# A change to a kernel

A Trainium2 kernel in Tile. Each change is traced through the code before it is run; then its result is given, and at the end why.

## The inputs

From the reference program:

~~~python
D_MODEL = 1024
BATCH = 1
SEQ = 256
DEPTH = 2
N_MIXERS = 2
A_CONFIGS = ((128, 1), (512, 4), (2048, 16))
A_GROUPS = len(A_CONFIGS)
A_HEADS = 16
A_HEAD_DIM = D_MODEL // A_HEADS
A_WIDTH = A_HEADS * A_HEAD_DIM
N_BUCKETS = 32
MAX_DISTANCE = 2048
B_HEADS = 4
B_DK = D_MODEL // 2 // B_HEADS
B_DV = D_MODEL // B_HEADS
B_QK = B_HEADS * B_DK
B_V = B_HEADS * B_DV
B_GATE_RANK = 16
B_TAU = 16.0
B_CHUNK = 64
B_IN = 2 * B_QK + B_V + B_GATE_RANK + B_V
D_FF = 2816
CONV_W = 3
EPS = 1e-6
NEG_INF = -1e30
N_A = (DEPTH + 1) // 2
N_B = DEPTH // 2
kernel_name = "hybrid_dilated_gla_convffn"
_drawn_inputs = setup_inputs
def setup_inputs(seed: int = 0) -> dict:
    key = jax.random.key(seed)
    ks = jax.random.split(key, 24)
    f32 = jnp.float32
    nrm = lambda k, shape, s: jax.random.normal(k, shape, f32) * s
    D = D_MODEL
    return {
        "x": nrm(ks[0], (BATCH, SEQ, D), 1.0),
        "c": nrm(ks[1], (BATCH, D), 1.0),
        "w_in_a": nrm(ks[2], (N_A, D, A_GROUPS * 3 * A_WIDTH), D ** -0.5),
        "w_out_a": nrm(ks[3], (N_A, A_WIDTH, D), A_WIDTH ** -0.5),
        "rel_bias": nrm(ks[4], (N_BUCKETS, A_GROUPS * A_HEADS), 0.5),
        "w_in_b": nrm(ks[5], (N_B, D, B_IN), D ** -0.5),
        "w_gate_b": nrm(ks[6], (N_B, B_GATE_RANK, B_QK), B_GATE_RANK ** -0.5),
        "b_gate_b": nrm(ks[7], (N_B, B_QK), 0.1),
        "gnorm_b": 1.0 + nrm(ks[8], (N_B, B_DV), 0.02),
        "w_out_b": nrm(ks[9], (N_B, B_V, D), B_V ** -0.5),
        "norm_mix": 1.0 + nrm(ks[10], (DEPTH, D), 0.02),
        "norm_ffn": 1.0 + nrm(ks[11], (DEPTH, D), 0.02),
        "w_ada": nrm(ks[12], (DEPTH, D, 6 * D), 0.5 * D ** -0.5),
        "b_ada": nrm(ks[13], (DEPTH, 6 * D), 0.02),
        "w_up": nrm(ks[14], (DEPTH, D, 2 * D_FF), D ** -0.5),
        "conv_w": nrm(ks[15], (DEPTH, CONV_W, 2 * D_FF), CONV_W ** -0.5),
        "conv_b": nrm(ks[16], (DEPTH, 2 * D_FF), 0.02),
        "w_down": nrm(ks[17], (DEPTH, D_FF, D), D_FF ** -0.5),
        "norm_final": 1.0 + nrm(ks[18], (D,), 0.02),
    }
def setup_inputs(seed=0):
    import zlib
    import numpy as np
    out = dict(_drawn_inputs(seed))
    spreads = {}
    factors = {'b_gate_b': 6.001,
     'gnorm_b': 8.0,
     'norm_mix': 6.756,
     'norm_ffn': 6.659,
     'conv_b': 6.834,
     'norm_final': 2.894}
    for name, (base, spread) in spreads.items():
        noise = np.random.default_rng([zlib.crc32(name.encode()), seed]).standard_normal(out[name].shape)
        drawn = base * np.exp(spread * noise) if base else spread * noise
        out[name] = __import__('jax').numpy.asarray(drawn.astype(out[name].dtype))
    for name, factor in factors.items():
        out[name] = (out[name] * factor).astype(out[name].dtype)
    return out
~~~

## The kernel

This version passes the check below. Parts that the changes do not touch are left out, as marked.

~~~python
import math
from contextlib import ExitStack, contextmanager
import numpy as np
import concourse.bass as bass
import concourse.tile as tile
from concourse import mybir
from concourse.masks import make_identity
from concourse._compat import with_exitstack
F32 = mybir.dt.float32
EXP_LN = "natural_log_exp_and_others"
F32R = mybir.dt.float32r
U32 = mybir.dt.uint32
AF = mybir.ActivationFunctionType
ALU = mybir.AluOpType
P = 128
D = 1024
T = 256
KT = D // P
E = 64
NPAIR = 8
NG = 3
FF = 2816
NFF = FF // P
NH_B = 4
CH = 64
EPS = 1e-6
NEG = -1e30
CONFIGS = ((128, 1), (512, 4), (2048, 16))
N_BUCKETS = 32
MAX_DISTANCE = 2048
ROWS = ((0, 512), (2, 128), (1, 128))
NROW = 768
KEYS = T + 2 * CH
C_BADA = 0
C_NMIX = C_BADA + 96
C_NFFN = C_NMIX + 16
C_NFIN = C_NFFN + 16
C_BG = C_NFIN + 8
C_GN = C_BG + 4
C_CW = C_GN + 2
C_CB = C_CW + 2 * 3 * 44
C_END = C_CB + 2 * 44
ADA_ORDER = [x for kt in range(KT) for x in ((0, kt), (1, kt))]
# ... lines 44 to 47 left out
def trunk(ctx: ExitStack, tc: tile.TileContext, I, out):
    nc = tc.nc
    PSUM = bass.MemoryType.PSUM
    const = ctx.enter_context(tc.tile_pool(name="const", bufs=1))
    state = ctx.enter_context(tc.tile_pool(name="state", bufs=1))
    wraw = ctx.enter_context(tc.tile_pool(name="wraw", bufs=4))
    wspl = ctx.enter_context(tc.tile_pool(name="wspl", bufs=3))
    tmp = ctx.enter_context(tc.tile_pool(name="tmp", bufs=3))
    psum = ctx.enter_context(tc.tile_pool(name="psum", bufs=2, space=PSUM))
    dram = ctx.enter_context(tc.tile_pool(name="dram", bufs=1, space=bass.MemoryType.DRAM))
    cycle = iter("pstspsts" * 1000)
    def bank(name="ps", tag=None):
        tag = tag or next(cycle)
        return psum.tile([P, 512], F32, tag=tag, name=name, bufs={"p": 2, "s": 4, "t": 2}[tag])
    mm = nc.tensor.matmul
    def exp_ln_after(last):
        with tc.issue_after(last.ins):
            nc.scalar.preload_act_table_set(EXP_LN)
    c_row = wspl.tile([P, 2048], F32, tag="whi", name="c_row")
    nc.scalar.dma_start(c_row[:1, :D], I["c"])
    c_col = const.tile([P, 2 * KT], F32, name="c_col")
    nc.scalar.dma_start(c_col, I["c_col"])
    x_all = state.tile([P, KT, T], F32, name="x_all")
# ... lines 71 to 73 left out
    small = const.tile([P, C_END], F32, name="small")
    nc.scalar.dma_start(small[:, :C_CW], I["small"][:, :C_CW])
    tab = const.tile([33, 48], F32, name="tab")
    nc.scalar.dma_start(tab[:32, :], I["rel_bias"])
    nc.vector.memset(tab[32:33, :], 1.0)
    oh = wspl.tile([P, 2048], F32, tag="whi", name="oh")
    nc.scalar.dma_start(oh[:33, :NROW], I["onehot"])
    def col(at):
        return small[:, at : at + 1]
    ones_d = const.tile([P, P], F32, name="ones_d")
    nc.vector.memset(ones_d, 1.0 / D)
    eps = const.tile([P, 1], F32, name="eps")
    nc.vector.memset(eps, EPS)
    ident = const.tile([P, P], F32, name="ident")
    make_identity(nc, ident)
    one_b = const.tile([P, 32], F32, name="one_b")
    def scale_terms(sub):
        at = C_BADA + 24 * sub + 8
        b = small[:, at : at + 96].rearrange("p (l k) -> p l k", l=2)[:, :, 0:KT]
        g = small[:, (C_NMIX, C_NFFN)[sub] :][:, 0:16].rearrange("p (l k) -> p l k", l=2)
        return nc.vector.scalar_tensor_tensor(one_b[:, 16 * sub : 16 * sub + 16].rearrange("p (l k) -> p l k", l=2), b, 1.0, g,
                                              op0=ALU.add, op1=ALU.mult)
    def keep_warm(n):
        ps = bank("warm")
        for i in range(n):
            mm(ps[:, :P], ones_d, ones_d, start=True, stop=True)
    keep_warm(4)
    silu_c = const.tile([P, 2 * KT], F32, name="silu_c")
    nc.scalar.activation(silu_c, c_col, AF.Silu)
    c_bc = const.tile([P, D], F32, name="c_bc")
    for n in range(2):
        ps = bank("cb", "t")
        last_c = mm(ps, ones_d[:1, :], c_row[:1, 512 * n : 512 * n + 512], start=True, stop=True)
        silu = nc.scalar.activation(c_bc[:, 512 * n : 512 * n + 512], ps, AF.Silu, scale=float(D))
    mod, last_mod = {}, [None]
    def ada_chunk(l, n, dmas=1):
        raw = wraw.tile([P, 2048], F32, tag="raw", name="ada_raw")
# ... lines 111 to 118 left out
        for s in range(2):
            piece, kt = ADA_ORDER[2 * n + s]
            if (l, n) == (0, 0):
                dot = ps[:, 2 * s : 2 * s + 1]
            else:
                dot = tmp.tile([P, 1], F32, tag="dot", name="dot", bufs=4)
# ... lines 125 to 128 left out
            m = state.tile([P, 1], F32, tag=f"mod{l}{piece}{kt}", name="mod")
            b = col(C_BADA + 48 * l + 8 * piece + kt)
            if piece in (1, 4):
                g = col((C_NMIX if piece == 1 else C_NFFN) + 8 * l + kt)
                b1 = (16 if piece == 4 else 0) + 8 * l + kt
                last = nc.scalar.activation(m, dot, AF.Identity, scale=g, bias=one_b[:, b1 : b1 + 1])
            else:
                last = nc.scalar.activation(m, dot, AF.Identity, bias=b)
            mod[l, piece, kt] = m
        return last
    last_load, copied, last_lo = [None], [None], [None]
    def split(src, n, dmas=1, after=((), ()), late=(), low=()):
        raw = wraw.tile([P, 2048], F32, tag="raw", name="raw")
        for i in range(dmas):
            c = slice(n * i // dmas, n * (i + 1) // dmas)
            last_load[0] = nc.sync.dma_start(raw[:, c], src[:, c])
        hi = wspl.tile([P, 2048], F32R, tag="whi", name="whi")
        lo = wspl.tile([P, 2048], F32R, tag="wlo", name="wlo")
        for i in range(0, n, n // 2):
            c = slice(i, i + n // 2)
            with behind(*after[i > 0]):
                copied[0] = nc.scalar.copy(hi[:, c], raw[:, c])
        for i in range(0, n, n // 2):
            c = slice(i, i + n // 2)
            with behind(*(late if i else low)):
                last_lo[0] = nc.vector.tensor_tensor(lo[:, c], raw[:, c], hi[:, c].bitcast(F32), op=ALU.subtract)
        return hi, lo
    def mm3(ps, a, b, start, stop):
        mm(ps, a[0], b[0], start=start, stop=False)
        mm(ps, a[0], b[1], start=False, stop=False)
        return mm(ps, a[1], b[0], start=False, stop=stop)
    def hpart(name, dt, n=KT):
        return [state.tile([P, T], dt, tag=f"{name}{k}", name=name) for k in range(n)]
    norm_ops = []
    def rstd_of(squares, n=D, tag=None):
        ps = bank("ms", tag)
        for i, sq in enumerate(squares):
            a = mm(ps[:, :T], ones_d, sq, start=(i == 0), stop=(i == len(squares) - 1))
        ln = tmp.tile([P, T], F32, tag="ln", name="ln", bufs=2)
        nc.scalar.activation(ln, ps[:, :T], AF.Ln, bias=eps[:, 0:1], scale=D / n)
        r = tmp.tile([P, T], F32, tag="rstd", name="rstd", bufs=2)
        norm_ops[:] = a, nc.scalar.activation(r, ln, AF.Exp, scale=-0.5)
        return r
    sums = {}
    def add_square(kt):
        sq = tmp.tile([P, T], F32, tag="sq", name="sq")
        i = nc.scalar.activation(sq, x[kt], AF.Square)
        def add(part, other):
            acc = tmp.tile([P, T], F32, tag="sqacc", name="sqacc")
            last_sum[:] = [(nc.gpsimd if kt < 3 else nc.vector).tensor_tensor(acc, sums[part], other, op=ALU.add)]
            sums[part] = acc
        part = 2 if kt < 3 else kt // 7
        if kt in (0, 3, 7):
# ... lines 182 to 189 left out
    def shift(pool, columns):
        pad = pool.tile([P, columns], F32, tag=f"pad{len(pads)}", name="pad")
        pads.append(pad)
# ... lines 193 to 196 left out
    def by_residue(ap):
        return ap.rearrange("p (i r) -> p r i", r=4)
    def in_order(ap):
        return ap.rearrange("p (r i) -> p i r", r=4)
    def grouped(ap):
        return ap.rearrange("p (r i) -> p r i", r=4)
    def as_tokens(ap):
        return ap.rearrange("p (i r) -> p i r", r=4)
    chain = {}
    squared = [None, None]
    @contextmanager
    def behind(*those):
        with ExitStack() as st:
            for i in those:
                st.enter_context(tc.issue_after(i.ins))
            yield
    def normed(l, sub, r, kt):
        xr = tmp.tile([P, T], F32, tag="xr", name="xr")
        a, sh = mod[l, 3 * sub + 1, kt], mod[l, 3 * sub, kt]
        nc.vector.scalar_tensor_tensor(xr, x[kt], a[:, 0:1], r, op0=ALU.mult, op1=ALU.mult)
        hi, lo = h_hi[kt][:, :], h_lo[kt][:, :]
        i = nc.scalar.activation(hi, xr, AF.Identity, bias=sh[:, 0:1])
        j = nc.vector.scalar_tensor_tensor(
            lo, xr, sh[:, 0:1], hi.bitcast(F32), op0=ALU.add, op1=ALU.subtract
        )
        chain[kt] = chain[7] = i, j
        return h_hi[kt], h_lo[kt]
    early_x = [state.tile([P, T + 16], F32, tag=f"ex{k}", name="early_x") for k in range(KT)]
    last_x, last_sum = [None, None], []
    def shift_columns(l, sub):
        with behind(*chain[7]):
            for kt in range(KT):
                nc.scalar.copy(early_x[kt][:, T : T + 1], mod[l, 3 * sub, kt])
    sixth = [None]
    def scale(l, sub, kt):
        i = nc.scalar.mul(early_x[kt][:, 0:T], x[kt], mod[l, 3 * sub + 1, kt][:, 0:1])
        if kt == 5:
            sixth[:1] = [i]
    def load_early(src):
        early = wraw.tile([P, 2048], F32, tag="raw", name="raw")
        nc.sync.dma_start(early[:, 0 : KT * P], src[:, 0 : KT * P])
        return early
    def all_normed(l, sub, tag, early):
        ps = bank("early", tag)
        def products(tiles):
            for kt in tiles:
                mm(ps[:, 0 : T + 1], early[:, P * kt : P * kt + P], early_x[kt][:, 0 : T + 1],
                   start=(kt == 0), stop=(kt == KT - 1))
# ... lines 245 to 248 left out
        def whole(out):
            dot = tmp.tile([P, 1], F32, tag="dot", name="dot", bufs=4)
            nc.scalar.copy(dot, ps[:, T : T + 1])
            nc.vector.tensor_tensor(out, ps[:, 0:T], r, op=ALU.mult)
            nc.scalar.activation(out, out, AF.Identity, bias=dot[:, 0:1])
            return out
        return [normed(l, sub, r, kt) for kt in range(KT)], whole
    def residual(l, sub, kt, ps):
        g = mod[l, 3 * sub + 2, kt]
        with behind(*(last_sum if kt == 7 else ())):
            i = last_x[kt // 7] = nc.vector.scalar_tensor_tensor(x[kt], ps, g[:, 0:1], x[kt], op0=ALU.mult, op1=ALU.add)
        if kt < 6:
            squared[1] = i
    def parts(w, at, n=P):
        return w[0][:, at : at + n], w[1][:, at : at + n]
    rows_d = dram.tile([16, NROW], F32, name="rows_d")
    at_pool = tc.tile_pool(name="att", bufs=2)
    att = at_pool.__enter__()
    shift(att, 24)
    rows = att.tile([16, NROW], F32, tag="pt", name="rows")
    def load_bias(u):
        r, both = rows_d[:, :], []
        for hh in range(2):
            b = att.tile([P, KEYS + 2], F32, tag=f"bias{hh}", name="bias")
            at = r.offset + (2 * u + hh) * NROW
            for odd in range(2):
                own = slice(CH * odd, CH * odd + CH)
                nc.sync.dma_start(b[own, 2 * CH :], bass.AP(r.tensor, at + odd, [[4, CH], [1, T + 2]]))
                nc.sync.dma_start(b[own, 0 : 2 * CH].rearrange("p (g x) -> p g x", g=2),
                                  bass.AP(r.tensor, at + 512, [[1, CH], [P, 2], [1, CH]]))
            both.append(b[:, :])
        return both
    sq = wspl.tile([P, 2048], F32, tag="wlo", name="sq").rearrange("p (k t) -> p k t", k=KT)
# ... lines 282 to 292 left out
    r = rstd_of([sq[:, i, :] for i in (0, 4, 5, 6, 7)])
    with behind(norm_ops[1]):
        term = ada_chunk(0, 0, dmas=2)
    rows_ps, at = [], 0
    with behind(norm_ops[0], last_mod[0]):
        keep_warm(3)
        for i, (g, n) in enumerate(ROWS):
            c = slice(at, at + n)
            ps = bank("rows", "tts"[i])[:16, 0:n]
            rows_ps.append((ps, c))
            mm(ps, tab[:, 16 * g : 16 * g + 16], oh[:33, c], start=True, stop=True)
            at += n
    w0, h = [], []
    n0 = 15 * P
    halves0 = (slice(0, n0 // 2), slice(n0 // 2, n0))
    before_dots, cast = (), ()
    for kt in range(KT):
        if kt:
            with behind(*before_dots):
                term = ada_chunk(0, kt, dmas=2 if kt == 1 else 1)
        a, sh = mod[0, 1, kt], mod[0, 0, kt]
        xr = tmp.tile([P, T], F32, tag="xr", name="xr")
        hhi, hlo = h_hi[kt][:, :], h_lo[kt][:, :]
        last_dve = nc.vector.scalar_tensor_tensor(xr, x[kt], a[:, 0:1], r, op0=ALU.mult, op1=ALU.mult)
        raw = wraw.tile([P, 2048], F32, tag="raw", name="raw")
        for c in halves0 if kt < 2 else (slice(0, n0),):
            last_load[0] = nc.sync.dma_start(raw[:, c], I["w0"][kt][:, c])
        whi = wspl.tile([P, 2048], F32R, tag="whi", name="whi")
        wlo = wspl.tile([P, 2048], F32R, tag="wlo", name="wlo")
        with behind(*((term,) if kt < 3 else ()), *cast):
            cast = nc.scalar.copy(whi[:, halves0[0]], raw[:, halves0[0]])
        with behind(*((cast,) if kt < 3 else ())):
            last_hhi = nc.scalar.activation(hhi, xr, AF.Identity, bias=sh[:, 0:1])
        with behind(*((last_hhi,) if kt < 3 else ())):
            cast = (nc.scalar.copy(whi[:, halves0[1]], raw[:, halves0[1]]),)
        for i in range(3):
            with behind(last_dve):
                if i == 1:
                    last_dve = nc.vector.scalar_tensor_tensor(hlo, xr, sh[:, 0:1], hhi.bitcast(F32), op0=ALU.add, op1=ALU.subtract)
                    chain[kt] = chain[7] = last_hhi, last_dve
                else:
                    c = halves0[i // 2]
                    last_dve = nc.vector.tensor_tensor(wlo[:, c], raw[:, c], whi[:, c].bitcast(F32), op=ALU.subtract)
        before_dots = (last_dve,)
        h.append((h_hi[kt], h_lo[kt]))
        w0.append((whi, wlo))
        if kt == 0:
            with behind(*cast):
                for ps, c in rows_ps:
                    nc.scalar.copy(rows[:, c], ps)
        if kt == 1:
            scale_terms(1)
    with tc.issue_after(last_load[0].ins):
        nc.sync.dma_start(rows_d, rows)
        nc.sync.dma_start(small[:, C_CW:], I["small"][:, C_CW:])
    o_hi, o_lo = [], []
    rest = [(0, n) for n in range(8, 24)] + [(1, n) for n in range(24)]
    def next_ada():
        if rest:
            ada_chunk(*rest.pop(0))
    heads = [slice(E * hh, E * hh + E) for hh in range(2)]
    def scores(q, k):
        s = [bank("s", "s") for _ in range(4)]
        for h in range(2):
            n = T + 2 * h
            for i, (a, b) in enumerate(((0, 0), (1, 0), (0, 1))):
                for hh, e in enumerate(heads):
                    last = mm(s[2 * h + hh][:, 0:n], q[0][a][e, P * h : P * h + P], k[0][b][e, 0:n], start=(i == 0), stop=(i == 2))
        own_keys = [(h, g, hh, odd) for h in range(2) for g in (1, 2) for hh, odd in ((0, 0), (1, 1), (0, 1), (1, 0))]
        with behind(last):
            for h, g, hh, odd in own_keys:
                at = T + 2 * h + CH * (g - 1)
                e, to = heads[hh], slice(CH * odd, CH * odd + CH)
                own = slice(P * h + CH * odd, P * h + CH * odd + CH)
                last = mm(s[2 * h + hh][to, at : at + CH], q[g][e, own], k[g][e, own], start=True, stop=True)
        return s, last
    def maxima(s, bias):
        m = tmp.tile([P, 16], F32, tag="m", name="m")
        prob = [att.tile([P, KEYS + 2], F32, tag="prob", name="prob", bufs=6) for _ in range(4)]
        for i in range(4):
            h, b = i // 2, bias[i % 2]
            n = KEYS + 2 * h
            back = bass.AP(b.tensor, b.offset + n - 1, [b.ap[0], [-1, n]])
            nc.vector.tensor_tensor_reduce(
                prob[i][:, 0:n], s[i][:, 0:n], back,
                op0=ALU.add, op1=ALU.max, scale=1.0, scalar=-3e38, accum_out=m[:, i : i + 1],
            )
        return prob, m
    def probabilities(prob, m):
        normed_p = []
        for h in range(2):
            rs, n = slice(2 * h, 2 * h + 2), KEYS + 2 * h
            nc.vector.tensor_scalar(m[:, 4:8][:, rs], m[:, 0:4][:, rs], -1.0, None, op0=ALU.mult)
            for i in (2 * h, 2 * h + 1):
                c = prob[i][:, 0:n]
                nc.scalar.activation(c, c, AF.Exp, bias=m[:, 4 + i : 5 + i], accum_out=m[:, 8 + i : 9 + i])
            nc.vector.reciprocal(m[:, 12:16][:, rs], m[:, 8:12][:, rs])
            for i in (2 * h, 2 * h + 1):
                f = m[:, 12 + i : 13 + i]
                pn = att.tile([P, KEYS], F32, tag="pn", name="pn", bufs=4)
                nc.vector.tensor_scalar(grouped(pn[:, 0:T]), by_residue(prob[i][:, 0:T]), f, None, op0=ALU.mult)
                nc.vector.tensor_scalar(pn[:, T:KEYS], prob[i][:, T + 2 * h : n], f, None, op0=ALU.mult)
                normed_p.append(pn)
        return normed_p, att.tile([P, 4, KEYS], F32, tag="pt", name="pt")
    def turn(tiles, normed_p, pt):
        for i in tiles:
            t = bank("t", "ttss"[i])
            for j in range(3):
                c = slice(P * j, P * j + P)
                last = nc.tensor.transpose(t[:, c], normed_p[i][:, c], ident)
            (nc.vector.tensor_copy if i % 2 else nc.scalar.copy)(pt[:, i, :], t[:, 0:KEYS])
        return last
    def outputs(u, v, pt):
        po = bank("po", "t")
        for n in range(2):
            for hh, e in ((1, heads[1]), (0, heads[0])):
                mm(po[e, :T].rearrange("p (a b) -> p a b", a=2), v[n][:, e], pt[:, hh::2, P * n : P * n + P], start=(n == 0), stop=False)
        for r in range(4):
            for hh, e in enumerate(heads):
                at = P * (r % 2) + P + E * hh
                last = mm(po[e, CH * r : CH * r + CH], v[r // 2][:, at : at + E],
                   pt[:, r // 2 * 2 + hh, T + CH * (r % 2) : T + CH * (r % 2) + CH], start=False, stop=(r == 3))
        hi = att.tile([P, T], F32R, tag=f"ohi{u}", name="ohi", bufs=1)
        lo = att.tile([P, T], F32R, tag=f"olo{u}", name="olo", bufs=1)
        src, hv, lv = in_order(po[:, :T]), as_tokens(hi), as_tokens(lo)
        nc.scalar.copy(hv, src)
        nc.vector.tensor_tensor(lv, src, hv.bitcast(F32), op=ALU.subtract)
        o_hi.append(hi)
        o_lo.append(lo)
        return last
    last_q = [None]
    def evacuate(q, k, g, pq, pk):
        if g:
            last_q[0] = nc.scalar.mul(q[g], pq, 0.125)
            return nc.vector.tensor_copy(k[g], pk)
        qh, ql = q[0]
        nc.scalar.mul(qh, pq, 0.125)
        nc.vector.scalar_tensor_tensor(ql, pq, 0.125, qh.bitcast(F32), op0=ALU.mult, op1=ALU.subtract)
        pk = in_order(pk)
        kh, kl = (as_tokens(z[:, 0:T]) for z in k[0])
        nc.scalar.copy(kh, pk)
        return nc.vector.tensor_tensor(kl, pk, kh.bitcast(F32), op=ALU.subtract)
    def by_group(v, pv, copy):
        top, low = slice(0, CH), slice(CH, P)
        copy(v[top, 0 : 2 * P], pv[top, 0 : 2 * P])
        copy(v[low, :].rearrange("p (g x) -> p g x", g=3)[:, ::2, :], pv[low, 0 : 3 * P].rearrange("p (g x) -> p g x", g=3)[:, ::2, :])
        copy(v[low, P : 2 * P], pv[top, 2 * P : 3 * P])
        copy(v[top, 2 * P : 3 * P], pv[low, P : 2 * P])
    def new_qk():
        q = [[att.tile([P, T], F32R, tag=f"q0{i}", name="q") for i in range(2)]]
        k = [[att.tile([P, T + 2], F32R, tag=f"k0{i}", name="k") for i in range(2)]]
        for z in k[0]:
            nc.gpsimd.memset(z[:, T:].bitcast(F32), 0.0)
        for g in (1, 2):
            q.append(att.tile([P, T], F32, tag=f"q{g}", name="q"))
            k.append(att.tile([P, T], F32, tag=f"k{g}", name="k"))
        return q, k
    def values(u, half, pv):
        with behind(*chain[7]):
            w = split(I["wv"][u - 1, half], 1536)
        for k4 in range(4):
            kt = 4 * half + k4
            wv = parts(w, 384 * k4, 384)
            for t in range(2):
                ht = [y[:, P * t : P * t + P] for y in h[kt]]
                end = mm3(pv[t][:, :384], ht, wv, kt == 0, kt == KT - 1)
        return end
    def queries(u, g, q, k, tag="p", after=()):
        w = split(I["wqk"][u - 2, g], 2048, after=(after, after))
        pqk = bank("pqk", tag)
        pq, pk = pqk[:, :T], pqk[:, T:]
        for kt in range(KT):
            s, e = kt == 0, kt == KT - 1
            mm3(pq, parts(w, 2 * P * kt), h[kt], s, False)
            end = mm3(pk, parts(w, 2 * P * kt + P), h[kt], False, e)
            if kt == 3:
                middle = end
        with behind(evacuate(q, k, g, pq, pk)):
            next_ada()
        return middle, end
    def by_groups(pv, other=nc.scalar.copy):
        v = [att.tile([P, NG * P], F32, tag=f"v{t}", name="v") for t in range(2)]
        for n in range(2):
            by_group(v[n], pv[n], (nc.scalar.copy, other)[n])
        return v
    def bias_of(u):
        with tc.issue_after(last_load[0].ins):
            return load_bias(u)
    b0 = [bank("pqk", tg) for tg in "ssspp"]
    pqk0 = [b[:, T * i : T * i + T] for b in b0[:3] for i in range(2)]
    pv = b0[3:]
    b1 = [bank("pqk", tg) for tg in "stt"]
    pqk1 = [b[:, T * i : T * i + T] for b in b1 for i in range(2)]
    for kt in range(KT):
        whi, wlo = w0[kt]
        hhi, hlo = h[kt]
        for part, (w, y) in enumerate(((whi, hhi), (whi, hlo), (wlo, hhi))):
            s, e = part == kt == 0, part == 2 and kt == KT - 1
            for piece in ((1, 0, 2) if kt == KT - 1 else range(3)):
                if piece == 1:
                    for t in range(2):
                        mm(pv[t][:, : NG * P], y[:, P * t : P * t + P], w[:, 6 * P : 9 * P], start=s, stop=e)
                    continue
                at, ps = ((0, pqk0), None, (9 * P, pqk1))[piece]
                for i in range(2 * NG):
                    mm(ps[i], w[:, at + P * i : at + P * i + P], y, start=s and i % 2 == 0, stop=e and i % 2 == 1)
    qk0, qk1 = new_qk(), new_qk()
    v = by_groups(pv, nc.vector.tensor_copy)
    for qk, pqk, g in ((qk0, pqk0, 0), (qk1, pqk1, 0), (qk0, pqk0, 1), (qk0, pqk0, 2), (qk1, pqk1, 1), (qk1, pqk1, 2)):
        evacuate(*qk, g, pqk[2 * g], pqk[2 * g + 1])
    pv = [bank("pv", "p") for _ in range(2)]
    end = values(1, 0, pv)
    bias = bias_of(0)
    with behind(end):
        s, last = scores(*qk0)
    with behind(last):
        values(1, 1, pv)
    v0, v = v, by_groups(pv)
    before = probabilities(*maxima(s, bias))
    qk = new_qk()
    with behind(last):
        end = queries(2, 0, *qk, tag="t", after=last_q)
    bias1 = bias_of(1)
    with behind(end[1]):
        s, last = scores(*qk1)
    raised = maxima(s, bias1)
    for u in range(2, NPAIR):
        if u > 2:
            bias = bias_of(u)
            qk = new_qk()
            with behind(last):
                queries(u, 0, *qk)
        with behind(last):
            middle, end = queries(u, 1, *qk)
        if u == 2:
            bias = bias_of(u)
            with tc.issue_after(last_load[0].ins):
                nc.sync.dma_start(x_all, I["xT"])
        with behind(middle):
            turn((0, 1), *before)
        with behind(end):
            turned = turn((2, 3), *before)
        if u == 2:
            turned_pt, before = before[1], probabilities(*raised)
        middle, end = queries(u, 2, *qk)
        if u == 2:
            with behind(end):
                outputs(0, v0, turned_pt)
                turn((0, 1), *before)
        pv = [bank("pv", "p") for _ in range(2)]
        end = values(u, 0, pv)
        if u == 2:
            with behind(end):
                turned = turn((2, 3), *before)
        if u < NPAIR - 1:
            end = values(u, 1, pv)
        with behind(end, turned):
            s, last = scores(*qk)
        with behind(last):
            last = outputs(u - 1, v, before[1])
        if u == NPAIR - 1:
            with behind(last):
                values(u, 1, pv)
        v = by_groups(pv)
        before = probabilities(*maxima(s, bias))
    def between(n, kt):
        if (n, kt) == (0, 3):
            turn((0, 1), *before)
        elif (n, kt) == (0, 6):
            turn((2, 3), *before)
        elif (n, kt) == (1, 3):
            outputs(NPAIR - 1, v, before[1])
    def project(src, o_of, l, sub, between=None):
        ends = []
        shift_columns(l, 1)
        def tile_of(n):
            ps = [bank("py", ("sppt" if between else "ppst")[n])] * 2
            if n == 3:
                ps[1] = bank("py", "s")
            return split(src[n], 2048), ps
        def products(n, w, ps, order):
            for kt, i in order:
                with behind(*(ends[n - 2 :][:1] if (n, kt) == (2, 2) else ())):
                    e = mm3(ps[i][:, T * i : T * i + T], parts(w, 2 * P * kt + P * i), o_of(kt),
                            kt == 0 and (n == 3 or i == 0), kt == KT - 1 and (n == 3 or i == 1))
                if between and i == 1 and n < 2:
                    with behind(e):
                        between(n, kt)
            return e
        def leave(n, ps):
            for i in range(2):
                residual(l, sub, 2 * n + i, ps[i][:, T * i : T * i + T])
                add_square(2 * n + i)
                scale(l, 1, 2 * n + i)
        order = [(kt, i) for kt in range(KT) for i in range(2)]
        first = []
        if between:
            first = [tile_of(n) for n in range(2)]
            for n in range(2):
                products(n, *first[n], order[:-2])
        for n in range(4):
            w, ps = first[n] if n < len(first) else tile_of(n)
            if n == 3:
                order.sort(key=lambda x: x[1])
            ends.append(products(n, w, ps, order[-2:] if n < len(first) else order))
            if n == 3:
                early = load_early(I["w_up"][l, 0])
            leave(n, ps)
            if n < len(first):
                next_ada()
        return early
    early = project(I["w_out_a"], lambda kt: (o_hi[kt], o_lo[kt]), 0, 0, between)
    at_pool.__exit__(None, None, None)
    last_pd = [None]
    def ffn(l, early):
        w_early = [split(I["w_up"][l, 0][:, KT * P :], KT * P)]
        with behind(*sixth):
            w_early.append(split(I["w_up"][l, 1], 2048, late=last_x[1:]))
        h, whole = all_normed(l, 1, "s", early)
        with tc.tile_pool(name=f"ffn{l}", bufs=2) as pool:
            shift(pool, 16)
            g_hi = [pool.tile([P, T], F32R, tag=f"ghi{i}", name="ghi", bufs=1) for i in range(NFF)]
            g_lo = [pool.tile([P, T], F32R, tag=f"glo{i}", name="glo", bufs=1) for i in range(NFF)]
            shift(pool, 8)
            level = {kt: [pool.tile([P, T], F32R, tag=f"lv{kt}{s}", name="lv", bufs=1) for s in range(2)] for kt in (6, 7)}
            for i in range(NFF):
                if i == 1:
                    with behind(*chain[7]):
                        for kt in level:
                            for s in range(2):
                                nc.scalar.copy(level[kt][s], h[kt][s])
                if i == 0:
                    pab, pab1 = bank("pab", "t"), bank("pab")
                    for kt in range(KT):
                        mm3(pab[:, :T], parts(w_early[0], P * kt), h[kt], kt == 0, kt == KT - 1)
                        for s in range(2):
                            mm3(pab1[:, T * s : T * s + T], parts(w_early[1], 2 * P * kt + P * s), h[kt],
                                kt == 0 and s == 0, kt == KT - 1 and s == 1)
                    with behind(*chain[5]):
                        pu = [whole(pool.tile([P, T], F32, tag="u", name="u")), pab[:, :T]]
                elif i == 1:
                    pu = [pab1[:, :T], pab1[:, T:]]
                else:
                    with behind(*(chain[5], chain[7])[min(i - 2, 1)]):
                        w = split(I["w_up"][l, i], 2048)
                    pab = bank("pab")
                    pu = [pab[:, :T], pab[:, T:]]
                    for kt in range(KT):
                        hk = level.get(kt, h[kt]) if i in (2, 12) else h[kt]
                        for s in range(2):
                            mm3(pu[s], parts(w, 2 * P * kt + P * s), hk, kt == 0 and s == 0, kt == KT - 1 and s == 1)
                ab = []
                for s in range(2):
                    f = i + NFF * s
                    cw = [col(C_CW + 132 * l + 44 * j + f) for j in range(3)]
                    r = pool.tile([P, T], F32, tag=f"r{s}", name="r")
                    u = pu[s]
                    nc.scalar.activation(r, u[:, :T], AF.Identity, scale=cw[2], bias=col(C_CB + 44 * l + f))
                    nc.vector.scalar_tensor_tensor(r[:, 1:T], u[:, 0 : T - 1], cw[1], r[:, 1:T],
                                                   op0=ALU.mult, op1=ALU.add)
                    nc.vector.scalar_tensor_tensor(r[:, 2:T], u[:, 0 : T - 2], cw[0], r[:, 2:T],
                                                   op0=ALU.mult, op1=ALU.add)
                    ab.append(r)
                sa = pool.tile([P, T], F32, tag="sa", name="sa")
                silu = nc.scalar.activation(sa, ab[0], AF.Silu)
                g32 = pool.tile([P, T], F32, tag="g32", name="g32")
                nc.vector.tensor_tensor(g32, sa, ab[1], op=ALU.mult)
                nc.scalar.copy(g_hi[i], g32)
                last_g = nc.vector.tensor_tensor(g_lo[i], g32, g_hi[i].bitcast(F32), op=ALU.subtract)
                if l == 0 and i % 5 == 4 and i < 20:
                    with behind(*chain[7]):
                        next_ada()
            exp_ln_after(silu)
            if l == 0:
                shift_columns(1, 0)
            for f2 in range(0, KT, 2):
                pd = [bank("pd") for _ in range(2)]
                if l == 1:
                    next_ada()
                for half, f in ((0, 0), (0, 1), (1, 0), (1, 1)):
                    w = split(I["w_down"][l, f2 + f, half], 11 * P)
                    for j in range(11):
                        i = 11 * half + j
                        last_pd[0] = mm3(pd[f][:, :T], parts(w, P * j), (g_hi[i], g_lo[i]), i == 0, i == NFF - 1)
                early = load_early(I["w_qk_b"][0]) if (l, f2) == (0, 6) else None
                for f in range(2):
                    residual(l, 1, f2 + f, pd[f][:, :T])
# ... lines 680 to 682 left out
                    if l == 1 and f2 + f < KT - 1:
                        nc.scalar.mul(x[f2 + f], x[f2 + f], col(C_NFIN + f2 + f))
                    if l == 0 and f2 < 6:
                        with behind(last_g):
                            next_ada()
        return early
    early = ffn(0, early)
    gl_pool = tc.tile_pool(name="gla", bufs=1)
    gla = gl_pool.__enter__()
    def gt(shape, name, dt=F32, bufs=1, tag=None):
        return gla.tile(shape, dt, tag=tag or name, name=name, bufs=bufs)
# ... lines 694 to 696 left out
    nbg = gt([P, NH_B], "nbg")
    nc.vector.tensor_scalar(nbg, small[:, C_BG : C_BG + 4], -1.0, None, op0=ALU.mult)
    PARTS = ((0, 1), (1, NH_B - 1))
    keep = gt([P, (NH_B - 1) * T], "keep", tag="D1")
    nc.gpsimd.memset(keep, 1.0)
    nc.gpsimd.memset(keep.rearrange("p (n c) -> p n c", c=CH)[:, :, 0:1], 0.0)
    with behind(*sixth):
        w_first = split(I["w_v_b"][0], 2048, late=last_x[1:])
    h, whole = all_normed(1, 0, "t", early)
    early_q = gt([P, T], "early_q")
# ... lines 707 to 711 left out
    def log_gates():
        with behind(*chain[5]):
            w_gl = split(I["w_glr"], 7 * 16 + P)
        ps = bank("glr", "t")
        for kt in range(KT):
            mm3(ps[:, :T], parts(w_gl, 16 * kt), h[kt], kt == 0, kt == KT - 1)
        glr = gt([16, T], "glr")
        glr_copy.append(nc.vector.tensor_copy(glr, ps[:16, :T]))
        shift(gla, 8)
        return [gates_of(*part, glr) for part in PARTS]
    def gates_of(first, n, glr):
        def new(name, tag, columns=n * T):
            return gt([P, columns], name, tag=f"{tag}{min(first, 1)}")
# ... lines 725 to 740 left out
        last = cs3[:, :, CH - 1 : CH]
# ... lines 742 to 750 left out
        return e_q, e_k, e_d, dec
    pv = [[bank("pv", tg) for _ in range(2)] for tg in "ps"]
    for n in range(4):
        with behind(*((), chain[5], chain[7], glr_copy)[n]):
            w = split(I["w_v_b"][n], 2048) if n else w_first
            if n > 1:
                next_ada()
        if n == 0:
            with behind(*chain[7]):
                whole(early_q)
        for i in range(2):
            kt = 2 * n + i
            for t in range(2):
                ht = [y[:, P * t : P * t + P] for y in h[kt]]
                for s in range(2):
                    mm3(pv[t][s], ht, parts(w, D * i + 512 * s, 512), kt == 0, kt == KT - 1)
        if n == 1:
            gates = log_gates()
    v = [gt([P, D], f"v{t}") for t in range(2)]
    for t in range(2):
        nc.scalar.copy(v[t][:, 0:512], pv[t][0])
        nc.vector.tensor_copy(v[t][:, 512:D], pv[t][1])
    o_n = []
    turned_keys = []
    def states(hd):
        if hd == 0:
            w = split(I["w_qk_b"][0][:, KT * P :], KT * P)
            pk = bank("pqk", "p")[:, :T]
            pq = early_q
            for kt in range(KT):
                mm3(pk, parts(w, P * kt), h[kt], kt == 0, kt == KT - 1)
        else:
            w = split(I["w_qk_b"][hd], 2048)
            pqk = bank("pqk", "p")
            pq, pk = pqk[:, :T], pqk[:, T:]
            for kt in range(KT):
                mm3(pq, parts(w, 2 * P * kt), h[kt], kt == 0, False)
                mm3(pk, parts(w, 2 * P * kt + P), h[kt], False, kt == KT - 1)
        part = min(hd, 1)
        e_q, e_k, e_d, dec = gates[part]
        own = hd - PARTS[part][0]
        c = slice(T * own, T * own + T)
        q_t, k_t, k_d = (gt([P, T], nm, bufs=2) for nm in ("q_t", "k_t", "k_d"))
        nc.vector.tensor_tensor(k_d, pk, e_d[:, c], op=ALU.mult)
        nc.vector.scalar_tensor_tensor(q_t, pq, P ** -0.5, e_q[:, c], op0=ALU.mult, op1=ALU.mult)
        last_key = nc.vector.tensor_tensor(k_t, pk, e_k[:, c], op=ALU.mult)
        ps = bank("kdt", "t")
        kd = gt([P, T], "kdT", bufs=2)
        for t in range(2):
            c = slice(P * t, P * t + P)
            nc.tensor.transpose(ps[:, c], k_d[:, c], ident)
        turned_keys[:] = nc.scalar.copy(kd, ps[:, :T]), last_key
        pa = bank("a", "s")
        for t in range(2):
# ... lines 805 to 816 left out
        for n in range(3):
            d = (kv[:, :T], ps[:, T:], kv[:, T:])[n]
            s = gt([P, T], f"st{n}", bufs=2)
            if n == 0:
                nc.scalar.copy(s, d)
            else:
                nc.vector.scalar_tensor_tensor(s, st[-1], dec[:, 4 * own + n : 4 * own + n + 1], d,
                                               op0=ALU.mult, op1=ALU.add)
            st.append(s)
        return q_t, a_t, st
    last_o = [None]
    def output(hd, *state):
        normed_output(hd, products(hd, *state))
    def products(hd, q_t, a_t, st):
# ... lines 831 to 841 left out
        return po
    def normed_output(hd, po, after=()):
        sq = gt([P, 2 * T], "osq", bufs=1)
        nc.scalar.activation(sq, po, AF.Square)
        acc = gt([P, T], "oacc", bufs=1)
        nc.vector.tensor_tensor(acc, sq[:, 0:T], sq[:, T : 2 * T], op=ALU.add)
        with behind(*after):
            rr = rstd_of([acc], 256, "s")
        on = gt([P, 2, T], f"on{hd}")
        for et in range(2):
            nc.vector.scalar_tensor_tensor(on[:, et, :], po[:, T * et : T * et + T], col(C_GN + et), rr,
                                           op0=ALU.mult, op1=ALU.mult)
        o_n.append(on)
    r_g = []
    def level_tiles():
        tiles = []
        for tag in ("A0", "B0", "C0", "cs0"):
            tiles.append(gt([P, T], "lv", F32R, tag=tag))
            with behind(turned_keys[0]):
                nc.scalar.copy(tiles[-1], h[len(tiles) // 3][1 - len(tiles) % 2])
        return tiles[0:2], tiles[2:4]
    def gate(n):
        level = level_tiles() if n == 2 else ()
        w = split(I["w_r_b"][n], 2048, **({} if n else dict(after=(turned_keys[:1], ()), low=turned_keys[1:])))
        pr = bank("pr", "p")
        for kt in range(KT):
# ... lines 868 to 874 left out
        if n < 2:
            nc.scalar.copy(r_g[-1], pr)
        else:
            with behind(*norm_ops[1:]):
# ... lines 879 to 887 left out
    for _ in range(3):
        next_ada()
    po3 = products(3, *s3)
    normed_output(2, po2, last_o)
    normed_output(3, po3)
    gate(1)
    next_ada()
    for n in range(4):
        if n > 1:
# ... lines 897 to 901 left out
        for et in range(2):
# ... lines 903 to 905 left out
            hi, lo = o[i]
            last_hi = nc.scalar.copy(hi, on)
            nc.vector.tensor_tensor(lo, on, hi.bitcast(F32), op=ALU.subtract)
    exp_ln_after(last_hi)
    early = project(I["w_out_b"], o.__getitem__, 1, 0)
    gl_pool.__exit__(None, None, None)
    ffn(1, early)
    halves = [slice(P * t, P * t + P) for t in range(2)]
    y_ps = [[bank("y") for _ in range(2)] for _ in halves]
    ps = bank("ms")
    nc.vector.tensor_scalar(x[7], x[7], col(C_NFIN + 7), None, op0=ALU.mult)
    def turned(tiles):
        for kt in tiles:
            for t, own in enumerate(halves):
                i = nc.tensor.transpose(y_ps[t][kt // 4][:, P * (kt % 4) : P * (kt % 4) + P], x[kt][:, own], ident)
        return i
    def mean_square(parts):
        for part in parts:
            for t, own in enumerate(halves):
                i = mm(ps[:, 2 * t : 2 * t + 2], sums[part][:, own], ones_d[:, 0:2], start=(part == t == 0), stop=(part == t == 1))
        return i
    with behind(last_pd[0]):
        last = mean_square([0])
    with behind(last):
        last = turned(range(2))
    with behind(last):
        last = mean_square([1])
    with behind(last):
        turned(range(2, KT))
    ln = tmp.tile([P, 4], F32, tag="m", name="ln")
    nc.scalar.activation(ln, ps[:, 0:4], AF.Ln, bias=eps[:, 0:1])
    r = tmp.tile([P, 4], F32, tag="m", name="rstd")
    nc.scalar.activation(r, ln, AF.Exp, scale=-0.5)
    y = wspl.tile([P, 2048], F32, tag="whi", name="y")
    for half in range(2):
        for t, own in enumerate(halves):
            c = slice(512 * half, 512 * half + 512)
            d = y[:, D * t : D * t + D][:, c]
            if t:
                nc.vector.tensor_scalar(d, y_ps[t][half], r[:, 2:3], None, op0=ALU.mult)
            else:
                nc.scalar.mul(d, y_ps[t][half], r[:, 0:1])
            (nc.sync if t or not half else nc.scalar).dma_start(out[own, c], d)
def _bias_onehot():
    oh = np.zeros((33, NROW), np.float32)
    exact = N_BUCKETS // 2
    at = 0
# ... lines 953 to 965 left out
def _laid_out(a):
    A = {}
    def vec(v):
        return v.reshape(-1, P).T
# ... lines 970 to 982 left out
    A["onehot"] = _bias_onehot()
    w = a["w_in_a"][0].reshape(KT, P, NG, 3, NPAIR, P)
    qk = w[:, :, :, 0:2]
    A["w0"] = np.concatenate(
        [
            qk[:, :, :, :, 0].reshape(KT, P, 6 * P),
            w[:, :, :, 2, 0].reshape(KT, P, 3 * P),
            qk[:, :, :, :, 1].reshape(KT, P, 6 * P),
        ],
        axis=2,
    )
    A["wqk"] = qk[:, :, :, :, 2:].transpose(4, 2, 1, 0, 3, 5).reshape(6, NG, P, 2048)
    A["wv"] = w[:, :, :, 2, 1:].reshape(2, 4, P, NG, 7, P).transpose(4, 0, 2, 1, 3, 5).reshape(7, 2, P, 1536)
    def pairs(w):
        n = w.shape[1] // 256
        return w.reshape(KT, P, n, 256).transpose(2, 1, 0, 3).reshape(n, P, 2048)
    A["w_out_a"] = pairs(a["w_out_a"][0])
    A["w_out_b"] = pairs(a["w_out_b"][0])
    wu = a["w_up"].reshape(2, KT, P, 2, NFF, P)
    A["w_up"] = wu.transpose(0, 4, 2, 1, 3, 5).reshape(2, NFF, P, 2048).copy()
    A["w_up"][:, 0] = wu[..., 0, :].transpose(0, 2, 3, 1, 4).reshape(2, P, 2048)
    wd = a["w_down"].reshape(2, 2, 11, P, KT, P)
    A["w_down"] = wd.transpose(0, 4, 1, 3, 2, 5).reshape(2, KT, 2, P, 11 * P)
    wb = a["w_in_b"][0]
    wqk = wb[:, 0:1024].reshape(KT, P, 2, NH_B, P)
    A["w_qk_b"] = wqk.transpose(3, 1, 0, 2, 4).reshape(NH_B, P, 2048).copy()
    A["w_qk_b"][0] = wqk[:, :, :, 0].transpose(1, 2, 0, 3).reshape(P, 2048)
    A["w_v_b"] = wb[:, 1024:2048].reshape(4, 2, P, D).transpose(0, 2, 1, 3).reshape(4, P, 2 * D)
    A["w_glr"] = wb[:, 2048:2064].reshape(KT, P, 16).transpose(1, 0, 2).reshape(P, KT * 16)
    A["w_glr"] = np.pad(A["w_glr"], ((0, 0), (0, P - 16)))
    A["w_r_b"] = pairs(wb[:, 2064:])
    A["w_gate"] = a["w_gate_b"][0]
    s, t = np.arange(P)[:, None], np.arange(P)[None, :]
    A["causal"] = np.stack([(s // CH == t // CH) & (s <= t)] * 2, axis=1).astype(np.float32)
    return {k: np.ascontiguousarray(v) for k, v in A.items()}
def build(arrays):
    import concourse.bacc as bacc
    nc = bacc.Bacc("TRN2", target_bir_lowering=False, num_devices=1, dynamic_dma_scratch_size=4096)
    I = {
        k: nc.dram_tensor(f"in_{k}", v.shape, mybir.dt.from_np(v.dtype), kind="ExternalInput").ap()
        for k, v in arrays.items()
    }
    out = nc.dram_tensor("out_y", (T, D), F32, kind="ExternalOutput").ap()
    with tile.TileContext(nc, schedule_with_timeline_sim=True) as tc:
        trunk(tc, I, out)
    return nc
def kernel(**inputs):
    from concourse.bass_utils import run_bass_kernel_spmd
    arrays = _laid_out({k: np.asarray(v) for k, v in inputs.items()})
    nc = build(arrays)
    r = run_bass_kernel_spmd(nc, [{f"in_{k}": v for k, v in arrays.items()}], core_ids=[0])
    y = r.results[0]["out_y"]
    return np.ascontiguousarray(y.reshape(1, T, D))
~~~

## The check

Each version is built for the chip and then run in the instruction-level simulator with its race detector on. The run must end, and the outputs must be finite and agree with the reference within bounds. A version can fail by a data race, a semaphore race, a deadlock, NaN or inf, wrong values, a read of memory that it has not written, or a refusal by the build. The simulator fills memory that was never written with NaN and refuses most reads of bytes that still belong to an earlier tile. Tile gives a tile its slot at its first write; tiles of one tag take their slots in the order in which the code first writes them, while other ready work may be reordered; a deadlock over slots is found when the kernel is built. The race detector takes semaphore waits and drains, with what follows from them, as order. Queue order serves between TensorE's matmuls and transposes, except in the row-tile case below; on another engine it does not order a compute instruction's write after an earlier compute instruction's read, whatever the distance. It also counts as data races, when nothing orders them, two engines on one PSUM bank and 32-partition quadrant, reads included; two matmuls from different row tiles of one tiling mode into one bank and quadrant; and two Pool instructions in which different Q7 cores both read or both write the same 16 partitions, the cores being counted from each operand's start partition. A wait on an engine's compute instruction covers its earlier compute instructions. Most reads of SBUF or PSUM bytes last written under another tensor's name are refused, padding included.

## Change 1, to the kernel above

~~~diff
--- before.py
+++ after.py
@@ -420,10 +420,9 @@
         o_hi.append(hi)
         o_lo.append(lo)
         return last
-    last_q = [None]
     def evacuate(q, k, g, pq, pk):
         if g:
-            last_q[0] = nc.scalar.mul(q[g], pq, 0.125)
+            nc.scalar.mul(q[g], pq, 0.125)
             return nc.vector.tensor_copy(k[g], pk)
         qh, ql = q[0]
         nc.scalar.mul(qh, pq, 0.125)
@@ -432,7 +431,8 @@
         kh, kl = (as_tokens(z[:, 0:T]) for z in k[0])
         nc.scalar.copy(kh, pk)
         return nc.vector.tensor_tensor(kl, pk, kh.bitcast(F32), op=ALU.subtract)
-    def by_group(v, pv, copy):
+    def by_group(v, pv):
+        copy = nc.scalar.copy
         top, low = slice(0, CH), slice(CH, P)
         copy(v[top, 0 : 2 * P], pv[top, 0 : 2 * P])
         copy(v[low, :].rearrange("p (g x) -> p g x", g=3)[:, ::2, :], pv[low, 0 : 3 * P].rearrange("p (g x) -> p g x", g=3)[:, ::2, :])
@@ -457,8 +457,8 @@
                 ht = [y[:, P * t : P * t + P] for y in h[kt]]
                 end = mm3(pv[t][:, :384], ht, wv, kt == 0, kt == KT - 1)
         return end
-    def queries(u, g, q, k, tag="p", after=()):
-        w = split(I["wqk"][u - 2, g], 2048, after=(after, after))
+    def queries(u, g, q, k, tag="p", low=()):
+        w = split(I["wqk"][u - 2, g], 2048, low=low)
         pqk = bank("pqk", tag)
         pq, pk = pqk[:, :T], pqk[:, T:]
         for kt in range(KT):
@@ -470,59 +470,61 @@
         with behind(evacuate(q, k, g, pq, pk)):
             next_ada()
         return middle, end
-    def by_groups(pv, other=nc.scalar.copy):
+    def by_groups(pv):
         v = [att.tile([P, NG * P], F32, tag=f"v{t}", name="v") for t in range(2)]
         for n in range(2):
-            by_group(v[n], pv[n], (nc.scalar.copy, other)[n])
+            by_group(v[n], pv[n])
         return v
     def bias_of(u):
         with tc.issue_after(last_load[0].ins):
             return load_bias(u)
-    b0 = [bank("pqk", tg) for tg in "ssspp"]
+    b0 = [bank("pqk", tg) for tg in "sttpp"]
     pqk0 = [b[:, T * i : T * i + T] for b in b0[:3] for i in range(2)]
     pv = b0[3:]
-    b1 = [bank("pqk", tg) for tg in "stt"]
+    b1 = [bank("pqk", tg) for tg in "sss"]
     pqk1 = [b[:, T * i : T * i + T] for b in b1 for i in range(2)]
     for kt in range(KT):
         whi, wlo = w0[kt]
         hhi, hlo = h[kt]
         for part, (w, y) in enumerate(((whi, hhi), (whi, hlo), (wlo, hhi))):
             s, e = part == kt == 0, part == 2 and kt == KT - 1
-            for piece in ((1, 0, 2) if kt == KT - 1 else range(3)):
+            for piece in range(3):
                 if piece == 1:
                     for t in range(2):
                         mm(pv[t][:, : NG * P], y[:, P * t : P * t + P], w[:, 6 * P : 9 * P], start=s, stop=e)
                     continue
                 at, ps = ((0, pqk0), None, (9 * P, pqk1))[piece]
-                for i in range(2 * NG):
+                for i in (2, 3, 4, 5, 0, 1):
                     mm(ps[i], w[:, at + P * i : at + P * i + P], y, start=s and i % 2 == 0, stop=e and i % 2 == 1)
-    qk0, qk1 = new_qk(), new_qk()
-    v = by_groups(pv, nc.vector.tensor_copy)
-    for qk, pqk, g in ((qk0, pqk0, 0), (qk1, pqk1, 0), (qk0, pqk0, 1), (qk0, pqk0, 2), (qk1, pqk1, 1), (qk1, pqk1, 2)):
-        evacuate(*qk, g, pqk[2 * g], pqk[2 * g + 1])
-    pv = [bank("pv", "p") for _ in range(2)]
-    end = values(1, 0, pv)
+    qk0, qk1, qk = new_qk(), new_qk(), new_qk()
+    for g in (1, 2, 0):
+        i = evacuate(*qk0, g, pqk0[2 * g], pqk0[2 * g + 1])
+        if g == 1:
+            first_k = i
+    middle, end = queries(2, 0, *qk, tag="t", low=(first_k,))
+    v0 = by_groups(pv)
+    for g in (0, 1, 2):
+        evacuate(*qk1, g, pqk1[2 * g], pqk1[2 * g + 1])
     bias = bias_of(0)
     with behind(end):
         s, last = scores(*qk0)
+    pv = [bank("pv", "p") for _ in range(2)]
     with behind(last):
-        values(1, 1, pv)
-    v0, v = v, by_groups(pv)
+        values(1, 0, pv)
+    end = values(1, 1, pv)
+    v = by_groups(pv)
     before = probabilities(*maxima(s, bias))
-    qk = new_qk()
-    with behind(last):
-        end = queries(2, 0, *qk, tag="t", after=last_q)
     bias1 = bias_of(1)
-    with behind(end[1]):
+    with behind(end):
         s, last = scores(*qk1)
     raised = maxima(s, bias1)
     for u in range(2, NPAIR):
         if u > 2:
             bias = bias_of(u)
             qk = new_qk()
-            with behind(last):
+        with behind(last):
+            if u > 2:
                 queries(u, 0, *qk)
-        with behind(last):
             middle, end = queries(u, 1, *qk)
         if u == 2:
             bias = bias_of(u)
~~~

### Trace

1. Hunks in order.
- `last_q` removed; `evacuate` no longer records its `nc.scalar.mul`.
- `by_group`/`by_groups`: all copies out of `pv` now run on ScalarE.
- `queries`: `after` replaced by `low`, passed to `split`; this orders the first `wlo` subtraction on VectorE.
- PSUM tags: `b0` "ssspp" becomes "sttpp", `b1` "stt" becomes "sss".
- Matmul order: `piece` always 0, 1, 2; `i` runs (2, 3, 4, 5, 0, 1).
- A third `new_qk()` is created before any evacuation. `queries(2, 0, *qk, tag="t")` moves ahead of `scores(*qk0)`. Evacuation orders change, and both `values(1, ·)` calls move after `scores(*qk0)`.
- Main loop: the two `behind(last)` blocks are merged.

2. Accumulation flags in the reordered product loop. Does a `start` clear a neighbour's bits? `start=s and i % 2 == 0`; `ps[2]`, `ps[3]` share bank 1, `ps[4]`, `ps[5]` bank 2, `ps[0]`, `ps[1]` bank 0. At kt=0, part 0 the even index still comes first in each bank. The Trainium skill, "PSUM — Partial Sum Buffer", gives this idiom: start on the first matmul in the bank only, later groups on disjoint columns overwrite. At kt=7, part 2, the stop falls on 3, 5, 1, the last write of each bank. The sums are unchanged.

3. PSUM count. `bufs={"p": 2, "s": 4, "t": 2}`. Before: s = 3+1, t = 2, p = 2. After: s = 1+3, t = 2, p = 2. Eight banks live either way, each tag within its count. Earlier `rows` banks ("tts") are released by the kt==0 copies, which are untouched.

4. Operands. `nc.scalar.copy` from PSUM to SBUF with a partition move (`v[low, P : 2 * P]` from `pv[top, ...]`) is the form `by_groups(pv)` already issues in the main loop with both copies on ScalarE. ScalarE reads PSUM and writes SBUF, fp32. No new dtype or engine pairing appears.

5. SBUF slots of the q/k tags. `att` is `tc.tile_pool(name="att", bufs=2)`. `new_qk` makes tags `q00`, `q01`, `k00`, `k01`, `q1`, `k1`, `q2`, `k2` with no `bufs` override, so two slots each. Three generations now exist: qk0, qk1, qk. A slot is given at first write, and first writes of a tag follow the order of the code. Question: who holds each tag's two slots when the third asks?
- `k00`, `k01`: first written by `nc.gpsimd.memset(z[:, T:].bitcast(F32), 0.0)` inside `new_qk`, so the order is qk0, qk1, qk. qk0 and qk1 take the slots. qk's memset needs one to be released.
- `q00`, `q01`: first written in `evacuate` with g=0, by `nc.scalar.mul(qh, pq, 0.125)` and the `scalar_tensor_tensor` into `ql`. Code order is now qk0 (loop `(1, 2, 0)`), then qk (inside `queries(2, 0, *qk, ...)`), then qk1 (loop `(0, 1, 2)`). qk0 and qk take the slots. qk1's needs a release.
- `q1`, `k1`, `q2`, `k2`: order qk0, qk1, then qk in the main loop at u=2. Ordinary rotation.

6. Who releases qk0's `q00` and `k00`? Their last readers are the matmuls of `scores(*qk0)`: `mm(s[2 * h + hh][:, 0:n], q[0][a][...], k[0][b][...])` for h=0,1 and hh=0,1. So both qk1's `q00` and qk's `k00` depend on all of these matmuls. The alternative releases come later still: qk's `q00` is read only by `scores(*qk)` at u=2, and qk1's `k00` only by `scores(*qk1)`, which needs qk1's `q00`.

7. What does `scores(*qk0)` need? `s = [bank("s", "s") for _ in range(4)]`: four tiles of tag "s". At that moment tag "s" holds `b0[0]` (qk0, g=0) and `b1[0]`, `b1[1]`, `b1[2]` (qk1, g=0,1,2).
- `b0[0]` is freed by `evacuate(*qk0, 0, ...)`, whose slots are free. One bank returns.
- `b1[1]`, `b1[2]` are freed by the g=1 and g=2 evacuations of qk1 into the second slots of `q1`, `k1`, `q2`, `k2`. These are other tags and can be scheduled ahead. Two more banks return.
- `b1[0]` is read by `nc.scalar.mul(qh, pq, 0.125)` and the `scalar_tensor_tensor` into `ql`, writing qk1's `q00` and `q01`. It is released only after those reads.
So `s[0]`, `s[1]`, `s[2]` get banks. `s[3]` (h=1, hh=1) needs the fourth. Could `s[0]` be released early instead? Its reader is `maxima`, which reads `s[i][:, 0:n]` with n = KEYS + 2h = 384, including columns 256 to 383. Those come from the `own_keys` matmuls, issued `with behind(last)` where `last` is the h=1, i=2, hh=1 matmul into `s[3]`. `s[0]` to `s[2]` cannot be freed before `s[3]` is written.

8. The cycle. `s[3]` needs `b1[0]` released. `b1[0]` needs qk1's `q00` written. qk1's `q00` comes third in its tag, after qk's, and needs qk0's slot. qk0's `q00` is read by the matmul into `s[3]` (`q[0][a][e, P : 2P]`, a=0). That matmul cannot run. The order makes the knot tighter without `s[3]` too: qk1's write must follow qk's first write, which holds the second slot until u=2. In the passing code the third `new_qk()` and `queries(2, 0, ...)` came after `scores(*qk0)`, and both g=0 evacuations preceded it with the two slots available. The move creates the cycle, and it holds on every schedule.

9. Does the moved `queries` itself stall earlier? Its "t" bank needs `b0[1]` or `b0[2]`, freed by qk0's g=1 and g=2 evacuations. Its `split` needs a `whi` slot of three (`wspl`, bufs=3), freed as the `w0` products finish. `low=(first_k,)` orders the subtraction behind the g=1 `tensor_copy`, which depends only on the products. Its matmuls run and `end` exists, so `with behind(end)` for the scores is met. Its `kh` write waits on qk's `k00` slot, which keeps the "t" bank busy and joins the same stall. The `behind(evacuate(...))` edge then holds `next_ada()` too; `ada_chunk` is partly left out and is not followed.

10. Remaining places. `v0` and `v` take the two slots of `v0`/`v1` tags as before. The new `pv` banks are first written in `values(1, 0, pv)` after `by_groups` empties the old ones, with `kt == 0` starting them. `values(1, 0)` then `(1, 1)` keep kt order 0 to 7. The merged block in the main loop issues the same edges for u=2, a middle u and u=7. The removed `after=last_q` was an issue-order edge only; the data dependencies on `raw` and `whi` remain with the scheduler.

11. Weighing. Flags, operands, bank totals and data flow are sound. One fault is certain: tag `q00` has two slots, taken by qk0 and qk, while qk1 needs one to free `b1[0]`, which `scores(*qk0)` needs before it can release qk0's slot. Nothing runs before the build, so no race or wrong value can come first. The forecast is a deadlock over slots, found when the kernel is built.

Verdict before the run: it deadlocks (chance of passing: 5 in 100).

### Result

The version deadlocked.

~~~text
DeadlockException: Deadlock detected!
Tile k_743 (needed by I-745, InstMemset from kernel.py::445) is waiting for a slot of tag 'k00' of pool 'att' (bufs=2); all of that tag's slots are held by k_723, k_733.
Tile k_744 (needed by I-746, InstMemset from kernel.py::445) is waiting for a slot of tag 'k01' of pool 'att' (bufs=2); all of that tag's slots are held by k_724, k_734.
Tile bias_1116 (needed by I-1117, InstDMACopy from kernel.py::276) is waiting for a slot of tag 'bias0' of pool 'att' (bufs=2); all of that tag's slots are held by bias_848, bias_996.
Tile bias_1121 (needed by I-1122, InstDMACopy from kernel.py::276) is waiting for a slot of tag 'bias1' of pool 'att' (bufs=2); all of that tag's slots are held by bias_1001, bias_853.
Tile s_861 (needed by I-869, InstMatmult from kernel.py::360) is waiting for a slot of tag 's' (without tag= or offset=, a tile's tag is its name) of pool 'psum' (bufs=4); all of that tag's slots are held by pqk_382, s_858, s_859, s_860.
Tile q_731 (needed by I-840, InstActivation from kernel.py::428) is waiting for a slot of tag 'q00' of pool 'att' (bufs=2); all of that tag's slots are held by q_721, q_741.
Tile raw_1266 (needed by I-1267, InstDMACopy from kernel.py::144) is waiting for a slot of tag 'raw' (without tag= or offset=, a tile's tag is its name) of pool 'wraw' (bufs=4); all of that tag's slots are held by ada_raw_1106, ada_raw_1227, ada_raw_820, raw_1168.
Tile whi_1170 (needed by I-1172, InstTensorCopy from kernel.py::150) is waiting for a slot of tag 'whi' (without tag= or offset=, a tile's tag is its name) of pool 'wspl' (bufs=3); all of that tag's slots are held by whi_1049, whi_894, whi_926.
If the tiles on a line above must be live at the same time, raise bufs= for their tag or give some of them another tag.
  line 1034, in kernel: nc = build(arrays)
  line 1028, in build: with tile.TileContext(nc, schedule_with_timeline_sim=True) as tc:
~~~

## Trying a fix

Step 8 found it: `q_731` is qk1's `q00`, shut out by `q_721` and `q_741`, so `pqk_382` keeps the bank that `s_861` needs. The repair must write qk1's g=0 tiles before those of `queries(2, 0, ...)`, which adds no SBUF.

~~~diff
--- before.py
+++ after.py
@@ -502,7 +502,8 @@
         if g == 1:
             first_k = i
+    evacuate(*qk1, 0, pqk1[0], pqk1[1])
     middle, end = queries(2, 0, *qk, tag="t", low=(first_k,))
     v0 = by_groups(pv)
-    for g in (0, 1, 2):
+    for g in (1, 2):
         evacuate(*qk1, g, pqk1[2 * g], pqk1[2 * g + 1])
     bias = bias_of(0)
~~~

Tag `q00` then goes to qk0 and qk1, all four "s" banks empty, and `scores(*qk0)` runs and releases the slots for qk. Until then the bank of `queries(2, 0, ...)` and the raw tile of its `next_ada()` stay held, but those scores need neither. Counts and space do not change. A second stall through the partly hidden `ada_chunk`, or an unseen race, remains possible but unlikely. Chance of passing: 88 in 100.

The patched version passed the check.

The run confirms that the new `q00` order lets the build finish and that nothing behind the deadlock fails the check; the patched version was not run on a chip. The patch cures the fault. It gives up only the place of qk1's g=0 evacuation after `queries(2, 0, ...)` and `by_groups(pv)`; the early products stay. "Must" was too strong for this repair: the message itself also names a larger `bufs=` or another tag, which were not tried. The forecast on the raw tile of `next_ada()` guessed at left-out lines of `ada_chunk`. The two edits were not tested apart.

## Why change 1 failed

The rule comes from the check's description: a tile gets its slot at its first write, and tiles of one tag are first written in code order. Pool `att` has `bufs=2`. Before the change, both g=0 evacuations in the setup came before the third set's, so the tile left waiting was not the one that had to empty an "s" bank for `scores(*qk0)`.

On a chip. The build stops while the instructions are being ordered, so no program exists and nothing reaches a chip.

The trace in hindsight. Steps 5 to 8 decided it: step 5 found the `q00` order qk0, qk, qk1, and step 8 closed the cycle through `s[3]`. The message confirms both, and the `k00`/`k01` waits. The patched version keeps the third `new_qk()` early and passes, so those `k00`/`k01` waits were not a cause of their own.

Step 1 is false where it says that both `values(1, ·)` calls move after `scores(*qk0)`: only `values(1, 0, pv)` moves, because `values(1, 1, pv)` already came after it. The verdict does not rest on this. Step 6 is false in three phrases. qk1's `q00` and qk's `k00` do not each depend on "all of these matmuls": those with a=1 do not read `q00`, and those with b=1 do not read `k00`. The matmul into `s[3]` that step 8 names has a=0, so the cycle stands. "qk's `q00` is read only by `scores(*qk)`": the `scalar_tensor_tensor` into `ql` also reads `qh.bitcast(F32)`. "qk1's `k00` only by `scores(*qk1)`": the `tensor_tensor` into `kl` also reads `kh.bitcast(F32)`. Both reads come earlier, so the release points stand.

Step 9 is too broad where it says that the `behind(evacuate(...))` edge holds `next_ada()`: `evacuate` returns a VectorE instruction, and `issue_after` ties only the block's instructions on that engine. The message lists `ada_raw_820` as a holder of tag `raw`, so that tile had already been written. Which instructions of `ada_chunk` were held cannot be read from the printed lines. The patched version keeps the matmul order, bank tags and ScalarE copies, which settles steps 2 to 4 for the simulator.

To carry over. When a change alters the order of first writes in a tag, list them in code order against its `bufs` and check that the tile left waiting is not one whose write must come before another slot, here a PSUM bank, is freed for the readers of the current slot holders.
